# Rescheduling of VectorE and ScalarE work: layer normalisation and the query split in the retention heads, and the silu/scan order in the recurrent branch with the ScalarE waits that go with it

A Trainium2 kernel in raw Bass, reviewed for correctness before it was run.

## The reference

~~~python
import jax, jax.numpy as jnp
from jax import lax
import numpy as np
D_MODEL = 1024
BATCH = 1
SEQ = 512
DEPTH = 2
DEC_BATCH = 8
DEC_SEQ = 8
PAST_LEN = 4096
PAGE_SIZE = 128
N_META = 16
RET_HEADS = 4
RET_DK = 256
RET_DV = 512
RET_QK = RET_HEADS * RET_DK
RET_V = RET_HEADS * RET_DV
CHUNK = 128
ROPE_BASE = 10000.0
LRU_WIDTH = 1536
LRU_BLOCKS = 16
LRU_BLOCK = LRU_WIDTH // LRU_BLOCKS
CONV_W = 4
LRU_C = 8.0
EPS = 1e-6
SPLIT_IDX = (RET_QK,
             2 * RET_QK,
             2 * RET_QK + RET_V,
             2 * RET_QK + 2 * RET_V,
             2 * RET_QK + 2 * RET_V + LRU_WIDTH,
             2 * RET_QK + 2 * RET_V + 2 * LRU_WIDTH,
             2 * RET_QK + 2 * RET_V + 2 * LRU_WIDTH + D_MODEL)
IN_COLS = 2 * RET_QK + 2 * RET_V + 2 * LRU_WIDTH + 2 * D_MODEL
kernel_name = "hybrid_retention_rglru_meta_step"
def rmsnorm(x, g):
    xf = x.astype(jnp.float32)
    y = xf * lax.rsqrt(jnp.mean(xf * xf, axis=-1, keepdims=True) + EPS)
    return (y * g.astype(jnp.float32)).astype(x.dtype)
def rope(x, pos):
    half = x.shape[-1] // 2
    inv = ROPE_BASE ** (-jnp.arange(half, dtype=jnp.float32) / half)
    ang = pos.astype(jnp.float32)[:, None] * inv[None, :]
    cos = jnp.cos(ang)[None, :, None, :]
    sin = jnp.sin(ang)[None, :, None, :]
    xf = x.astype(jnp.float32)
    x1, x2 = xf[..., :half], xf[..., half:]
    return jnp.concatenate([x1 * cos - x2 * sin, x2 * cos + x1 * sin], axis=-1)
def retention_log_gamma():
    return jnp.log1p(-(2.0 ** (-5.0 - jnp.arange(RET_HEADS, dtype=jnp.float32))))
def retention_chunk(q, k, v, S, log_g):
    L = q.shape[1]
    idx = jnp.arange(L, dtype=jnp.float32)
    diff = idx[:, None] - idx[None, :]
    decay = jnp.where((diff >= 0)[None], jnp.exp(log_g[:, None, None] * jnp.maximum(diff, 0.0)[None]), 0.0)
    scores = jnp.einsum('blhd,bmhd->bhlm', q, k) * decay[None]
    inner = jnp.einsum('bhlm,bmhe->blhe', scores, v)
    cross_decay = jnp.exp(log_g[None, :] * (idx[:, None] + 1.0))
    cross = jnp.einsum('blhd,bhde->blhe', q, S) * cross_decay[None, :, :, None]
    state_decay = jnp.exp(log_g[None, :] * (L - 1.0 - idx)[:, None])
    S_new = jnp.exp(log_g * L)[None, :, None, None] * S + jnp.einsum(
        'blhd,blhe->bhde', k * state_decay[None, :, :, None], v)
    return inner + cross, S_new
def retention_prompt(q, k, v, log_g):
    B = q.shape[0]
    S0 = jnp.zeros((B, RET_HEADS, RET_DK, RET_DV), jnp.float32)
    o_meta, S = retention_chunk(q[:, :N_META], k[:, :N_META], v[:, :N_META], S0, log_g)
    def to_chunks(t):
        t = t[:, N_META:]
        n = t.shape[1] // CHUNK
        return t.reshape((B, n, CHUNK) + t.shape[2:]).swapaxes(0, 1)
    def body(S_c, qkv):
        qc, kc, vc = qkv
        o, S_n = retention_chunk(qc, kc, vc, S_c, log_g)
        return S_n, o
    S, o = lax.scan(body, S, (to_chunks(q), to_chunks(k), to_chunks(v)))
    o = o.swapaxes(0, 1).reshape(B, -1, RET_HEADS, RET_DV)
    return jnp.concatenate([o_meta, o], axis=1), S
def group_norm(o, g):
    mu = jnp.mean(o, axis=-1, keepdims=True)
    var = jnp.mean(jnp.square(o - mu), axis=-1, keepdims=True)
    y = (o - mu) * lax.rsqrt(var + EPS)
    B, L = o.shape[0], o.shape[1]
    return y.reshape(B, L, RET_V) * g.astype(jnp.float32)
def causal_conv(xb, buf, w, b):
    L = xb.shape[1]
    xp = jnp.concatenate([buf.astype(xb.dtype), xb], axis=1)
    y = b + sum(xp[:, j:j + L] * w[j] for j in range(CONV_W))
    return y, xp[:, -(CONV_W - 1):]
def rglru(xc, h0, w_r, b_r, w_i, b_i, lam):
    B, L, W = xc.shape
    xf = xc.astype(jnp.float32)
    xblk = xf.reshape(B, L, LRU_BLOCKS, LRU_BLOCK)
    r = jax.nn.sigmoid(jnp.einsum('blnc,ncd->blnd', xblk, w_r.astype(jnp.float32)).reshape(B, L, W) + b_r.astype(jnp.float32))
    i = jax.nn.sigmoid(jnp.einsum('blnc,ncd->blnd', xblk, w_i.astype(jnp.float32)).reshape(B, L, W) + b_i.astype(jnp.float32))
    log_a = -LRU_C * r * jax.nn.softplus(-lam.astype(jnp.float32))
    a = jnp.exp(log_a)
    bterm = jnp.sqrt(-jnp.expm1(2.0 * log_a)) * (i * xf)
    bterm = bterm.at[:, 0].add(a[:, 0] * h0.astype(jnp.float32))
    def comb(left, right):
        a1, b1 = left
        a2, b2 = right
        return a1 * a2, a2 * b1 + b2
    _, h = lax.associative_scan(comb, (a, bterm), axis=1)
    return h, h[:, -1]
def mixer_layer(x, pos, S0, conv_buf, h0, is_prompt, ln_g, w_in, cw, cb, w_r, b_r, w_i, b_i, lam, gn_g, w_a, w_b, w_o):
    B, L, _ = x.shape
    xn = rmsnorm(x, ln_g)
    proj = xn @ w_in
    q, k, v, z_a, x_b, z_b, g_a, g_b = jnp.split(proj, SPLIT_IDX, axis=-1)
    q = rope(q.reshape(B, L, RET_HEADS, RET_DK), pos)
    k = rope(k.reshape(B, L, RET_HEADS, RET_DK), pos) * (RET_DK ** -0.5)
    v = v.reshape(B, L, RET_HEADS, RET_DV).astype(jnp.float32)
    log_g = retention_log_gamma()
    if is_prompt:
        ret, S_new = retention_prompt(q, k, v, log_g)
    else:
        ret, S_new = retention_chunk(q, k, v, S0.astype(jnp.float32), log_g)
    o_a = group_norm(ret, gn_g).astype(x.dtype) * jax.nn.silu(z_a)
    xc, conv_new = causal_conv(x_b, conv_buf, cw, cb)
    h, h_last = rglru(xc, h0, w_r, b_r, w_i, b_i, lam)
    o_b = h.astype(x.dtype) * jax.nn.silu(z_b)
    merged = jax.nn.sigmoid(g_a) * (o_a @ w_a) + jax.nn.sigmoid(g_b) * (o_b @ w_b)
    return x + merged @ w_o, S_new, conv_new, h_last
def setup_inputs(seed: int = 0) -> dict:
    key = jax.random.key(seed)
    ks = jax.random.split(key, 24)
    f32 = jnp.float32
    a0 = jax.random.uniform(ks[12], (DEPTH, LRU_WIDTH), f32, 0.9, 0.999)
    return {
        "x_prompt": jax.random.normal(ks[0], (BATCH, SEQ, D_MODEL), f32),
        "x_sample": jax.random.normal(ks[1], (DEC_BATCH, DEC_SEQ, D_MODEL), f32),
        "state_ret": 0.3 * jax.random.normal(ks[2], (DEPTH, DEC_BATCH, RET_HEADS, RET_DK, RET_DV), f32),
        "state_conv": jax.random.normal(ks[3], (DEPTH, DEC_BATCH, CONV_W - 1, LRU_WIDTH), f32),
        "state_rglru": 0.5 * jax.random.normal(ks[4], (DEPTH, DEC_BATCH, LRU_WIDTH), f32),
        "meta_tokens": jax.random.normal(ks[5], (N_META, D_MODEL), f32),
        "ln_gain": 1.0 + 0.02 * jax.random.normal(ks[6], (DEPTH, D_MODEL), f32),
        "w_in": jax.random.normal(ks[7], (DEPTH, D_MODEL, IN_COLS), f32) * D_MODEL ** -0.5,
        "conv_w": jax.random.normal(ks[8], (DEPTH, CONV_W, LRU_WIDTH), f32) * CONV_W ** -0.5,
        "conv_b": 0.01 * jax.random.normal(ks[9], (DEPTH, LRU_WIDTH), f32),
        "w_r": jax.random.normal(ks[10], (DEPTH, LRU_BLOCKS, LRU_BLOCK, LRU_BLOCK), f32) * LRU_BLOCK ** -0.5,
        "b_r": 0.01 * jax.random.normal(ks[11], (DEPTH, LRU_WIDTH), f32),
        "w_i": jax.random.normal(ks[13], (DEPTH, LRU_BLOCKS, LRU_BLOCK, LRU_BLOCK), f32) * LRU_BLOCK ** -0.5,
        "b_i": 0.01 * jax.random.normal(ks[14], (DEPTH, LRU_WIDTH), f32),
        "lru_lambda": jnp.log(a0) - jnp.log1p(-a0),
        "gn_gain": 1.0 + 0.02 * jax.random.normal(ks[15], (DEPTH, RET_V), f32),
        "w_a": jax.random.normal(ks[16], (DEPTH, RET_V, D_MODEL), f32) * RET_V ** -0.5,
        "w_b": jax.random.normal(ks[17], (DEPTH, LRU_WIDTH, D_MODEL), f32) * LRU_WIDTH ** -0.5,
        "w_o": jax.random.normal(ks[18], (DEPTH, D_MODEL, D_MODEL), f32) * D_MODEL ** -0.5,
        "final_gain": 1.0 + 0.02 * jax.random.normal(ks[19], (D_MODEL,), f32),
    }
def reference(x_prompt, x_sample, state_ret, state_conv, state_rglru, meta_tokens, ln_gain, w_in, conv_w, conv_b,
              w_r, b_r, w_i, b_i, lru_lambda, gn_gain, w_a, w_b, w_o, final_gain):
    B = x_prompt.shape[0]
    meta = jnp.broadcast_to(meta_tokens.astype(x_prompt.dtype)[None], (B, N_META, D_MODEL))
    xp = jnp.concatenate([meta, x_prompt], axis=1)
    pos_p = jnp.arange(xp.shape[1], dtype=jnp.int32)
    xs = x_sample
    pos_s = PAST_LEN + jnp.arange(xs.shape[1], dtype=jnp.int32)
    ret_p, conv_p, h_p, ret_s, conv_s, h_s = [], [], [], [], [], []
    for l in range(DEPTH):
        params = (ln_gain[l], w_in[l], conv_w[l], conv_b[l], w_r[l], b_r[l], w_i[l], b_i[l], lru_lambda[l],
                  gn_gain[l], w_a[l], w_b[l], w_o[l])
        xp, S_pl, c_pl, h_pl = mixer_layer(
            xp, pos_p, None, jnp.zeros((B, CONV_W - 1, LRU_WIDTH), xp.dtype),
            jnp.zeros((B, LRU_WIDTH), jnp.float32), True, *params)
        xs, S_sl, c_sl, h_sl = mixer_layer(
            xs, pos_s, state_ret[l], state_conv[l], state_rglru[l], False, *params)
        ret_p.append(S_pl); conv_p.append(c_pl); h_p.append(h_pl)
        ret_s.append(S_sl); conv_s.append(c_sl); h_s.append(h_sl)
    y_prompt = rmsnorm(xp, final_gain)[:, N_META:]
    y_sample = rmsnorm(xs, final_gain)
    return (y_prompt, y_sample,
            jnp.stack(ret_p), jnp.stack(conv_p), jnp.stack(h_p),
            jnp.stack(ret_s), jnp.stack(conv_s), jnp.stack(h_s))
_drawn_inputs = setup_inputs
def setup_inputs(seed=0):
    import zlib
    import numpy as np
    out = dict(_drawn_inputs(seed))
    spreads = {}
    factors = {'b_r': 23.056, 'b_i': 8.0, 'gn_gain': 6.314, 'final_gain': 8.029}
    for name, (base, spread) in spreads.items():
        noise = np.random.default_rng([zlib.crc32(name.encode()), seed]).standard_normal(out[name].shape)
        drawn = base * np.exp(spread * noise) if base else spread * noise
        out[name] = __import__('jax').numpy.asarray(drawn.astype(out[name].dtype))
    for name, factor in factors.items():
        out[name] = (out[name] * factor).astype(out[name].dtype)
    return out
~~~

## The kernel before

This version passed the check below.

Parts that the change does not touch are left out, as marked.

~~~python
import concourse.bass as bass
from concourse import mybir
from contextlib import ExitStack
import numpy as np
D_MODEL, DEPTH, SEQ, N_META = 1024, 2, 512, 16
DEC_BATCH, DEC_SEQ, PAST_LEN = 8, 8, 4096
HEADS, DK, DV = 4, 256, 512
LRU, LRU_BLOCK, CONV_W, LRU_C = 1536, 96, 4, 8.0
EPS, ROPE_BASE = 1e-6, 10000.0
P = 128
TP = N_META + SEQ
TS = DEC_BATCH * DEC_SEQ
T = TP + TS
HALF = T // 2
HALVES = ((0, HALF), (HALF, T))
KT = D_MODEL // P
LT = LRU // P
GROUPS = 4
TB = 5
TAIL = T - 4 * P
TAILP = TP - 4 * P
BLK = [P, P, P, P, TAIL]
RING = 4
AHEAD = 3
S_RING = 4
PAIRS = ((0, 0), (0, 1), (1, 0), (1, 1), (1, 2), (2, 1), (2, 2))
GATE_ROWS = (((0, 0, 96),), ((0, 96, 128), (1, 0, 64)), ((1, 64, 128), (2, 0, 32)), ((2, 0, 128),))
GATE_RECTS = ((1, 0, 96, 128, 96, 128), (1, 2, 96, 128, 0, 64), (1, 1, 0, 64, 96, 128), (1, 3, 0, 64, 0, 64),
              (2, 3, 64, 128, 64, 128), (2, 5, 64, 128, 0, 32), (2, 4, 0, 32, 64, 128), (2, 6, 0, 32, 0, 32),
              (0, 0, 0, 128, 0, 128), (3, 6, 0, 128, 0, 128))
SCORE_JOBS = (((0, 0, 256, 0),), ((0, 256, 512, 0),), ((1, 0, 384, 0),), ((2, 0, 256, 0),),
              ((3, 0, 128, 0), (4, 0, TAIL, 128)))
KEY_BLOCKS = ((0, 1), (2, 3), (4,))
STACK = 4
QUAD = 32
PAIRED = 2
GROWS = 6
ORDER = (0, 2, 5, 7, 1, 3, 4, 6)
RAW = 4
VALUE_ORDER = (4, 0, 1, 2, 3)
# ... lines 41 to 49 left out
PARTS = len(pieces(0))
SC_OFF = (0, 512, 896, 1152, 1280)
SC_W = 1280 + P
ROWS = 32
XPAD = TP + 3 + DEC_BATCH * (DEC_SEQ + 3)
C_COS, C_SIN = 0, T
C_D4 = 2 * T
C_KD = C_D4 + HEADS * TAIL
C_GQ = C_KD + HEADS * TB
C_G8 = C_GQ + HEADS * DEC_SEQ
C_QT = C_G8 + HEADS
C_ID = C_QT + HEADS * TAILP
C_W = C_ID + P
L_LN, L_GN = 0, KT
L_CW = L_GN + HEADS * 4
L_CB = L_CW + LT * CONV_W
L_BR = L_CB + LT
L_BI = L_BR + LT
L_LAM = L_BI + LT
L_CST = L_LAM + LT
L_H0 = L_CST + LT * DEC_BATCH * 3
L_W = L_H0 + LT * DEC_BATCH
SEQS = 1 + DEC_BATCH
def constants():
# ... lines 74 to 77 left out
    pos = np.concatenate([np.arange(TP), np.tile(PAST_LEN + np.arange(DEC_SEQ), DEC_BATCH)]).astype(np.float32)
# ... lines 79 to 102 left out
class Phase:
    def __init__(self, before, passes, units, jobs):
        ring = [name for name, _ in jobs if name[0] != "apart"]
        self.passes, self.units, self.count = passes, units, len(ring)
        self.job0, self.unit0, self.full0 = before
# ... lines 108 to 121 left out
def phases():
    r = []
    for t in range(4):
        r += halves(("proj", t), 1)
    r += [(("apart", u), 1) for u in range(3)] + [(("v", j), j // 3) for j in range(4)]
    for t in range(8, 11):
        r += halves(("proj", t), 1)
# ... lines 129 to 135 left out
    for g in range(2):
        def apart(which):
            return [(("apart", g, which, gate, n), 0) for gate in range(2) for n in range(2)]
        for t in range(5):
            l += halves(("proj", g, t), 1)
        l += apart(0) + halves(("proj", g, 5), 1) + apart(1)
        for gate in range(2):
            l += halves(("gate", g, 3, gate), 0)
        l += apart(2)
    four = [x for t in range(4) for x in halves(("proj", t), 1)]
    b = []
# ... lines 147 to 156 left out
UNITS = DEPTH * UNITS_LAYER
def trunk(nc, x_in, w_units, gate_w, packs, final_gain, consts, decay, state_ret,
          y_out, ret_p, ret_s, conv_out, h_out):
    f32, f32r = mybir.dt.float32, mybir.dt.float32r
    ALU, ACT = mybir.AluOpType, mybir.ActivationFunctionType
    MUL, ADD, SUB = ALU.mult, ALU.add, ALU.subtract
    ds = bass.ds
    ctx = ExitStack()
    with ctx:
# ... lines 166 to 201 left out
        R = place([("qk", [P, 4, T], f32), ("qk_hi", [P, 4, T], f32r), ("vo", [P, TB * 512], f32),
# ... lines 203 to 258 left out
        x_scr = nc.dram_tensor("x_scr", [DEPTH - 1, P, KT * T], f32, kind="Internal").ap()
        k_scr = nc.dram_tensor("k_scr", [TAIL // 8, STACK, 8, DK], f32, kind="Internal").ap()
        v_scr = nc.dram_tensor("v_scr", [TAIL // 8, STACK, 8, DV], f32, kind="Internal").ap()
        pair = [ctx.enter_context(nc.psum_tensor(f"bank{i}", [P, 2 * 512], f32)) for i in range(RING // 2)]
        pair += [ctx.enter_context(nc.psum_tensor(n, [P, 2 * 512], f32)) for n in ("sums", "last")]
# ... lines 264 to 268 left out
        def sem(name):
            return ctx.enter_context(nc.semaphore(name))
# ... lines 271 to 288 left out
            "vth_ready", "scm_ready", "sch_ready", "zero_ready", "rest_ready", "scr_in", "st_in"))
        v_tail_full, v_tail_ready = sem("v_tail_full"), sem("v_tail_ready")
        zt_ready, ktok_ready, vtok_ready, sc_ready = (sem(n) for n in (
            "zt_ready", "ktok_ready", "vtok_ready", "sc_ready"))
        oraw_ready, o_last_full, var_ready, rsd_ready, on_ready = (sem(n) for n in (
            "oraw_ready", "o_last_full", "var_ready", "rsd_ready", "on_ready"))
        s_in = [sem(f"s_in{i}") for i in range(S_RING)]
        s_out = [sem(f"s_out{i}") for i in range(S_RING)]
        s_upd, sp_ready, sp_out = sem("s_upd"), sem("sp_ready"), sem("sp_out")
        spx_hi, spx_lo, tail_full, tail_ready = sem("spx_hi"), sem("spx_lo"), sem("tail_full"), sem("tail_ready")
        grown_full, grown_free = sem("grown_full"), sem("grown_free")
        oa_ready, oah_ready, oal_ready, r_done, ret_stored = (sem(n) for n in (
            "oa_ready", "oah_ready", "oal_ready", "r_done", "ret_stored"))
        gwh_ready, gwl_ready, xch_ready, xcl_ready = (sem(n) for n in (
            "gwh_ready", "gwl_ready", "xch_ready", "xcl_ready"))
        gw_free, gw_in = sem("gw_free"), [sem("gw_in0"), sem("gw_in1")]
        xb_ready, xc_ready, zlt_ready, i_ready, at_ready, sqrt_ready, ob_ready = (sem(n) for n in (
            "xb_ready", "xc_ready", "zlt_ready", "i_ready", "at_ready", "sqrt_ready", "ob_ready"))
        gate_free, mix_in = sem("gate_free"), [sem("mix_in0"), sem("mix_in1")]
        lru_left = sem("lru_left")
        lru_out, obh_ready, obl_ready = sem("lru_out"), sem("obh_ready"), sem("obl_ready")
        ga_ready, ga_used, gb_ready = sem("ga_ready"), sem("ga_used"), sem("gb_ready")
        mg_ready, mgh_ready, mgl_ready = sem("mg_ready"), sem("mgh_ready"), sem("mgl_ready")
        y_ready, y_stored, passed = sem("y_ready"), sem("y_stored"), sem("passed")
        def wait_job(eng, ph, l, it, name):
            p = PH[ph]
            if p.ends[name]:
                eng.wait_ge(unit_done, l * UNITS_LAYER + it * p.units + (p.unit0 + p.nth[name]))
            else:
                eng.wait_ge(psum_full, l * FULL_LAYER + it * p.full + (p.full0 + p.nth[name]))
        def apart(eng):
            eng.sem_inc(passed, 1)
        def psum_of(ph, name):
            return bank[PH[ph].index[name] % RING]
        def freed(ph, name):
            return bank_free[PH[ph].index[name] % RING]
        def wait_bank(eng, ph, l, it, name):
            p = PH[ph]
            n = p.index[name]
            eng.wait_ge(bank_free[n % RING], l * (JOBS_LAYER // RING) + it * (p.count // RING)
                        + ((p.job0 + n) // RING + 1))
        GROUP = [2] + [4] * DEPTH
        NORM_AT = {1: (0, 1), 2: (2,), 3: (3, 4), 4: (5, 6), 5: (7,)}
        def buffer(n, k):
            return k // 2 % 2 if GROUP[n] == 2 else k % 2
        def added(n, k):
            each = [sum(1 for j in range(KT) if j % g) for g in GROUP]
            return sum(each[:n]) + sum(1 for j in range(k + 1) if j % GROUP[n])
        def is_value(u):
            at = u % UNITS_LAYER
            return at < HEADS * 16 and 4 <= at % 16 < 8
        def arrived(u):
            return 16 * sum(2 if is_value(n) else 1 for n in range(u % RING, u + 1, RING))
        def v_bank(j):
            return psum_of("R", ("v", j)) if j < 4 else v_last
        def split_hi(act, ph, l, it, i):
            p = PH[ph]
            n = i + AHEAD
            if l * UNITS_LAYER + it * p.units + p.unit0 + n >= UNITS:
                return
            act.wait_ge(unit_in[n % RING], arrived(l * UNITS_LAYER + it * p.units + p.unit0 + n))
            act.activation(w_hi[:, n % RING, :], w_raw[:, n % RING, :], ACT.Copy).then_inc(unit_hi, 1)
        def split_lo(dve, ph, l, it, i):
            p = PH[ph]
            n = i + AHEAD
            if l * UNITS_LAYER + it * p.units + p.unit0 + n >= UNITS:
                return
            dve.wait_ge(unit_hi, l * UNITS_LAYER + it * p.units + (p.unit0 + n + 1))
            dve.tensor_tensor(w_lo[:, n % RING, :], w_raw[:, n % RING, :], w_hi[:, n % RING, :].bitcast(f32),
                              SUB).then_inc(unit_lo, 1)
        block = ctx.enter_context(nc.Block())
        @block.sync
        def _(sp):
            def load_x(k):
                sp.dma_start(acc[:, k:k + 2, :].rearrange("p k t -> p (k t)"), x_in[:, k * T:(k + 2) * T])\
                    .then_inc(x_init[k // 2], 16)
            def load_unit(i):
                sp.dma_start(w_raw[:, i, :], w_units[i]).then_inc(unit_in[i], 16)
            sp.dma_start(lp[:, 0:KT], packs[0][:, 0:KT]).then_inc(gain_in, 16)
            load_x(0)
            load_unit(0)
            load_x(2)
            load_x(4)
            load_x(6)
            load_unit(1)
# ... lines 374 to 429 left out
        def _(pool):
# ... lines 431 to 440 left out
            for l in range(0, DEPTH):
# ... lines 442 to 448 left out
                for h in range(0, HEADS):
# ... lines 450 to 465 left out
                    for pair in range(S_RING // PAIRED):
                        pool.wait_ge(s_upd, hh * (DEC_BATCH // PAIRED) + (pair + 1))
                        apart(pool)
                        for n in range(pair * PAIRED, pair * PAIRED + PAIRED):
                            store_state(n)
                        for n in range(pair * PAIRED, pair * PAIRED + PAIRED):
                            pool.wait_ge(s_out[n], (hh * uses(n) + 1) * 16)
                            apart(pool)
                            load_state(n + S_RING)
                    power(slice(0, 4), P, hh * 2 + 1)
                    power(slice(4, 5), P, hh * 2 + 2)
                    for k in range(3):
                        what = (slice(None),) + pieces(l)[k]
                        pool.wait_ge(oah_ready, hh * PARTS + (k + 1))
                        apart(pool)
                        pool.tensor_tensor(oa_lo[what], oa[what], oa_hi[what].bitcast(f32), SUB).then_inc(oapl_ready, 1)
                    pool.dma_start(dec[:, :], decay[ds(h + 1, 1)].rearrange("o p w -> (o p) w")).then_inc(dec_in, 16)
                    pool.wait_ge(sp_ready, hh + 1)
                    apart(pool)
                    dst = ret_p[ds(l, 1), ds(h, 1), :].rearrange("l h (c p) e -> p (l h c) e", c=2)
                    pool.dma_start(dst, Sp[:, :, :]).then_inc(sp_out, 16)
                    for pair in range(S_RING // PAIRED, DEC_BATCH // PAIRED):
                        pool.wait_ge(s_upd, hh * (DEC_BATCH // PAIRED) + (pair + 1))
                        apart(pool)
                        for n in range(pair * PAIRED, pair * PAIRED + PAIRED):
                            store_state(n)
# ... lines 492 to 495 left out
                def load_gates(g):
                    pool.wait_ge(gw_free, l * 6 + (g + 1))
                    apart(pool)
                    src = gate_w[l * GROUPS + g].rearrange("p (a q c) -> p a q c", a=2, q=len(PAIRS))
                    dst = gw[:, g % 2, :, :].rearrange("p a (q c) -> p a q c", q=4)
# ... lines 501 to 506 left out
                def mixes(g):
                    gg = l * GROUPS + g
                    pool.wait_ge(gw_free, l * 6 + g + 2)
                    for tiles_done, parts in ((2, ((0, 0, 96, 128), (0, 1, 0, 96), (1, 1, 64, 128))), (3, ((1, 2, 0, 64),))):
                        for which, ready in enumerate((xch_ready, xcl_ready)):
                            pool.wait_ge(ready, gg * 3 + tiles_done)
                            apart(pool)
                            for to, tile, r0, r1 in parts:
                                mix(g, to, tile, r0, r1, which)
# ... lines 516 to 525 left out
                mixes(3)
                pool.wait_ge(ob_ready, l * LT + LT)
                apart(pool)
                pool.dma_start(xT[:, :, :].rearrange("p k t -> p (k t)"), x_in if l == 0 else x_scr[l - 1])\
                    .then_inc(x_again, 16)
# ... lines 531 to 545 left out
        def _(act):
# ... lines 547 to 586 left out
            for l in range(0, DEPTH):
# ... lines 588 to 594 left out
                for h in range(0, HEADS):
# ... lines 596 to 603 left out
                    for i in range(11):
# ... lines 605 to 613 left out
                        if h == 0:
                            for k in NORM_AT.get(i, ()):
                                norm_hi(k)
                        if i == 2:
# ... lines 618 to 664 left out
                def xb(it, g, t):
                    gg = l * GROUPS + it * 2 + g
                    if t == 0:
                        act.wait_ge(xc_ready, gg * 3 + 1)
                        apart(act)
                    act.activation(xpad[:, t, TP + 3:].rearrange("p (b x) -> p b x", b=DEC_BATCH)[:, :, 0:3],
                                   lp[:, ds(it * (6 * DEC_BATCH * 3) + (L_CST + (g * 3 + t) * DEC_BATCH * 3),
# ... lines 672 to 690 left out
                def high_xc(gg, t):
                    act.wait_ge(xc_ready, gg * 3 + (t + 2))
                    apart(act)
                    act.activation(xc_hi[:, t, :], xc[:, t, :], ACT.Copy).then_inc(xch_ready, 1)
                def tanh_zl(it, g, t):
                    gg = l * GROUPS + it * 2 + g
                    if t < 2 and gg >= 1:
                        act.wait_ge(ob_ready, (gg - 1) * 3 + t + 1)
                        apart(act)
                    elif t == 2 and gg >= 2:
                        act.wait_ge(ob_ready, (gg - 2) * 3 + t + 1)
                        apart(act)
                    for n, (a, b) in enumerate(cut(l)):
                        name = (("proj", g, 3 + t), n)
# ... lines 705 to 707 left out
                def gates(it, g, which):
                    for gate, (dst, bias) in enumerate(((rr, L_BR), (ii, L_BI))):
# ... lines 710 to 712 left out
                        else:
                            name = ("apart", g, which, gate, 1)
                            both = pair[2 + gate]
                        wait_job(act, "L", l, it, name)
                        apart(act)
                        for tile, r0, r1 in GATE_ROWS[which]:
                            ins = act.activation(dst[r0:r1, tile, :].rearrange("p (n t) -> p n t", n=2),
                                                 both[r0:r1, :].rearrange("p (n t) -> p n t", n=2)[:, :, 0:HALF],
                                                 ACT.Sigmoid, bias=lp[r0:r1, ds(it * 6 + (bias + g * 3 + tile), 1)])
                        if which == 3:
                            ins.then_inc(freed("L", (name[0], 0)), 1)
                            act.drain().then_inc(freed("L", name), 1)
                        else:
                            ins.then_inc(gate_free, 1)
                def tanh_g(ph, it, i):
                    for n, (a, b) in enumerate(cut(l)):
                        name = (("proj", i), n)
                        if ph == "GB":
                            act.wait_ge(ga_used, l * 16 + it * 8 + (i * 2 + n + 1))
                        wait_job(act, ph, l, it, name)
                        apart(act)
                        act.activation(sg[:, ds(it * 4 + i, 1), a:b].rearrange("p o t -> p (o t)"),
                                       psum_of(ph, name)[:, 0:b - a], ACT.Tanh, scale=0.5)\
                           .then_inc(freed(ph, name), 1)
                        act.drain().then_inc(ga_ready if ph == "GA" else gb_ready, 1)
                xb(0, 0, 0)
                split_hi(act, "L", l, 0, 0)
                for it in range(0, 2):
                    for g in range(2):
                        gg = l * GROUPS + it * 2 + g
                        xb(it, g, 1)
                        split_hi(act, "L", l, it, g * 6 + 1)
                        act.wait_ge(gw_in[g], (l * 2 + it + 1) * 16 * len(GATE_RECTS))
                        act.activation(gw_hi[:, :, :], gw[:, g, :, :], ACT.Copy).then_inc(gwh_ready, 1)
                        high_xc(gg, 0)
                        xb(it, g, 2)
                        split_hi(act, "L", l, it, g * 6 + 2)
                        high_xc(gg, 1)
                        act.activation(spare[:, :], ones[:, 0:8], ACT.Sigmoid)
                        tanh_zl(it, g, 0)
                        split_hi(act, "L", l, it, g * 6 + 3)
                        tanh_zl(it, g, 1)
                        split_hi(act, "L", l, it, g * 6 + 4)
                        high_xc(gg, 2)
                        gates(it, g, 0)
                        tanh_zl(it, g, 2)
                        gates(it, g, 1)
                        act.drain().then_inc(i_ready, 1)
                        gates(it, g, 3)
                        split_hi(act, "L", l, it, g * 6 + 5)
                        split_hi(act, "L", l, it, g * 6 + 6)
                        gates(it, g, 2)
                        act.drain().then_inc(i_ready, 1)
                        act.sem_inc(gw_free, 1)
                        act.wait_ge(par_ready, l + 1)
                        apart(act)
                        for t in range(3):
                            act.activation(aa[:, t, :], rr[:, t, :], ACT.Exp, scale=lam_nc[:, ds(it * 6 + (g * 3 + t), 1)])
                            act.drain()
                            act.activation(rr[:, t, :], rr[:, t, :], ACT.Tanh, scale=lam_c[:, ds(it * 6 + (g * 3 + t), 1)])\
                               .then_inc(at_ready, 1)
                        if (it, g) != (1, 1):
                            xb(it + g, 1 - g, 0)
                        else:
                            tanh_g("GA", 0, 0)
                        act.drain()
                        for t in range(3):
                            act.activation(rr[:, t, :], rr[:, t, :], ACT.Sqrt).then_inc(sqrt_ready, 1)
                for ph in ("GA", "GB"):
                    if ph == "GB":
                        act.wait_ge(ob_ready, l * LT + LT)
                        for k in range(LT):
                            act.activation(ob_hi[:, k, first:], ob[:, k, first:], ACT.Copy).then_inc(obh_ready, 1)
                    for it in range(0, 2):
                        for i in range(4):
                            if (ph, it, i) != ("GA", 0, 0):
                                tanh_g(ph, it, i)
                                split_hi(act, ph, l, it, i)
                done = 0
                for m in range(KT):
                    if m >= 1:
                        split_hi(act, "B", l, 0, done)
                        done += 1
                    act.wait_ge(mg_ready, l * KT + (m + 1))
                    act.activation(xn_hi[:, m, first:], acc[:, m, first:], ACT.Copy).then_inc(mgh_ready, 1)
                    if m % 2 == 0 or m == KT - 1:
                        split_hi(act, "B", l, 0, done)
                        done += 1
                for it in range(0, 2):
                    for i in range(4):
                        k = it * 4 + i
# ... lines 804 to 830 left out
        def _(dve):
# ... lines 832 to 865 left out
            for l in range(0, DEPTH):
# ... lines 867 to 889 left out
                for h in range(0, HEADS):
# ... lines 891 to 900 left out
                    def grow_four(c):
                        dve.wait_ge(grown_full, hh * GROWS + (4 + c + 1))
                        for s in range(S_RING):
# ... lines 904 to 906 left out
                            if c == 1 and s % PAIRED:
                                dve.drain().then_inc(s_upd, 1)
                    def silu(i, which=(0, 1)):
                        for n in which:
                            a, b = cut(l)[n]
# ... lines 912 to 919 left out
                    for i in range(11):
# ... lines 921 to 941 left out
                                dve.wait_ge(const_in, 32)
                                dve.wait_ge(qz_clear, l + 1)
                                for c in range(2):
                                    for g in range(2):
                                        at = g * (QUAD + DEC_SEQ) + 16
                                        dve.tensor_tensor(
                                            qz[:, c, :].rearrange("p (j r) -> p j r", j=4)[:, :, at:at + DEC_SEQ],
                                            qk[:, c, TP:T].rearrange("p (j r) -> p j r", j=4)
                                            [:, :, g * DEC_SEQ:g * DEC_SEQ + DEC_SEQ],
                                            cst[:, ds(h * DEC_SEQ + C_GQ, DEC_SEQ)].rearrange("p (o t) -> p o t", o=1)
                                            .to_broadcast([P, 4, DEC_SEQ]), MUL)
                                dve.tensor_tensor(qt[:, :, :], qk[:, 0:2, 4 * P:TP],
                                                  cst[:, h * TAILP + C_QT:(h + 1) * TAILP + C_QT]
                                                  .rearrange("p (o t) -> p o t", o=1).to_broadcast([P, 2, TAILP]), MUL)
                            if i % 2:
                                dve.drain().then_inc(qk_ready, 1)
                            if i == 3:
                                dve.wait_ge(ret_stored, hh + 1)
                        elif i == 9:
                            grow(0, 0)
                            silu(i, (0,))
                            grow(0, 1)
                            silu(i, (1,))
                        elif i >= 8:
                            silu(i)
                        if i in (4, 5):
                            for n in ((0, 1), (2,))[i - 4]:
                                dve.wait_ge(kt_full, hh * 3 + n + 1)
                                for j in KEY_BLOCKS[n]:
                                    rows, at = BLK[j], j % 2 * DK
                                    made = dve.tensor_scalar(ktok[0:rows, j, :], kt_bank[n][0:rows, at:at + DK],
                                                             cst[0:rows, ds(h * TB + (C_KD + j), 1)], None, MUL)
                                made.then_inc(kt_free, 1)
                            if i == 5:
                                dve.drain().then_inc(kt_ready, 1)
                        if i == 7:
                            dve.wait_ge(vth_ready, hh * TB + 1)
                            dve.tensor_tensor(vtok_lo[0:TAIL, 4, :], v_last[0:TAIL, :],
                                              vtok_hi[0:TAIL, 4, :].bitcast(f32), SUB).then_inc(v_tail_ready, 1)
                        if i != 9:
                            split_lo(dve, "R", l, h, i)
                        if h == 0:
                            for k in {1: (0, 1), 2: (2,), 3: (3, 4), 4: (5, 6), 5: (7, 8)}.get(i, ()):
                                norm(k)
                        if i == 2:
                            dve.wait_ge(qkh_ready, hh * 2 + 1)
                            dve.tensor_tensor(qt_lo[:, :, :], qt[:, :, :], qt_hi[:, :, :].bitcast(f32), SUB)
                            dve.tensor_tensor(qk_lo[:, 0:2, :], qk[:, 0:2, :], qk_hi[:, 0:2, :].bitcast(f32), SUB)
                        if i == 5:
                            dve.wait_ge(qkh_ready, hh * 2 + 2)
                            dve.tensor_tensor(qk_lo[:, 2:4, :], qk[:, 2:4, :], qk_hi[:, 2:4, :].bitcast(f32), SUB)
                            dve.drain().then_inc(qkl_ready, 1)
                            dve.wait_ge(kth_ready, hh + 1)
                            dve.tensor_tensor(ktok_lo[:, 0:4, :], ktok[:, 0:4, :], ktok_hi[:, 0:4, :].bitcast(f32), SUB)
                            dve.tensor_tensor(ktok_lo[0:TAIL, 4, :], ktok[0:TAIL, 4, :],
                                              ktok_hi[0:TAIL, 4, :].bitcast(f32), SUB)
                            dve.drain().then_inc(ktok_ready, 1)
                        if i == 7:
                            for n, j in enumerate(VALUE_ORDER[1:]):
                                dve.wait_ge(vth_ready, hh * TB + (n + 2))
                                dve.tensor_tensor(vtok_lo[:, j, :], v_bank(j)[:, :], vtok_hi[:, j, :].bitcast(f32),
                                                  SUB).then_inc(freed("R", ("v", j)), 1)
                            dve.drain().then_inc(vtok_ready, 1)
                        if i == 9:
                            grow(1, 0)
                            dve.memset(sc[:, SC_OFF[4]:SC_W], 0.0)
                            dve.drain()
                            dve.wait_ge(dec_in, hh * 16 + 16)
                            for n in range(len(SCORE_JOBS)):
                                name = ("score", n)
                                wait_job(dve, "R", l, h, name)
                                j, a, b, _ = SCORE_JOBS[n][0]
                                made = dve.tensor_tensor(sc[:, SC_OFF[j] + a:SC_OFF[j] + b],
                                                         psum_of("R", name)[:, 0:b - a], dec[:, a:b], MUL)
                                if n < len(SCORE_JOBS) - 1:
                                    made.then_inc(freed("R", name), 1)
                            last, ps = sc[0:TAIL, SC_OFF[4]:SC_W], psum_of("R", name)[:, P:P + TAIL]
                            dve.tensor_tensor(last[:, 0:TAILP], ps[0:TAIL, 0:TAILP],
                                              cst[0:TAIL, ds(h * TAIL + C_D4, TAILP)], MUL)
                            dve.tensor_tensor(
                                last.rearrange("p (j r) -> p j r", j=4)[:, :, 16:32],
                                ps[0:TAIL, TAILP:TAIL].rearrange("p (j r) -> p j r", j=4),
                                cst[0:TAIL, ds(h * TAIL + (C_D4 + TAILP), TS)].rearrange("p (j r) -> p j r", j=4),
                                MUL).then_inc(freed("R", name), 1)
                            dve.drain().then_inc(scm_ready, 1)
                            grow(1, 1)
                            dve.wait_ge(sch_ready, hh + 1)
# ... lines 1029 to 1081 left out
                    dve.tensor_scalar(oa[:, 3, middle:4 * P], ps[:, middle:4 * P], gain, None, MUL)
                    silu(11, (0,))
                    dve.drain()
                    gate(3, first, middle, ps[:, first:middle]).then_inc(freed("R", ("oT", 3)), 1)
# ... lines 1086 to 1100 left out
                    low_oa(4)
                    silu(11, (1,))
                    dve.drain()
                    dve.tensor_tensor(oa[:, 3, middle:], oa[:, 3, middle:], zz[:, 3, middle:], MUL)
# ... lines 1105 to 1153 left out
                def conv(it, g, t):
# ... lines 1155 to 1170 left out
                    dve.scalar_tensor_tensor(xc[:, t, TP:T].rearrange("p (b x) -> p b x", b=DEC_BATCH),
                                             xs[:, :, 3:11], w(3), cs[:, :, 0:8], MUL, ADD).then_inc(xc_ready, 1)
                def silu(it, g, t):
                    gg = l * GROUPS + it * 2 + g
                    for n, (a, b) in enumerate(cut(l)):
# ... lines 1176 to 1197 left out
                def scan(it, g, t):
                    gg, tile = l * GROUPS + it * 2 + g, g * 3 + t
                    dve.drain()
                    dve.wait_ge(sqrt_ready, gg * 3 + (t + 1))
                    dve.tensor_tensor(ii[:, t, :], ii[:, t, :], rr[:, t, :], MUL)
                    firsts = aa[:, t, TP:T].rearrange("p (b x) -> p b x", b=DEC_BATCH)[:, :, 0]
                    b_first = ii[:, t, TP:T].rearrange("p (b x) -> p b x", b=DEC_BATCH)[:, :, 0]
                    dve.tensor_tensor(h_first[:, :], firsts,
                                      lp[:, ds(it * (6 * DEC_BATCH) + (L_H0 + tile * DEC_BATCH), DEC_BATCH)], MUL)
                    dve.drain()
                    dve.tensor_tensor(b_first, b_first, h_first[:, :], ADD)
                    dve.memset(firsts, 0.0)
                    dve.drain()
                    dve.tensor_tensor_scan(rr[:, t, :], aa[:, t, :], ii[:, t, :], 0.0, MUL, ADD)
                    dve.drain()
                    dve.tensor_copy(h_new[:, ds(it * 6 + tile, 1), 0:1].rearrange("p o x -> p (o x)"),
                                    rr[:, t, TP - 1:TP])
                    dve.tensor_copy(h_new[:, ds(it * 6 + tile, 1), 1:].rearrange("p o x -> p (o x)"),
                                    rr[:, t, TP:T].rearrange("p (b x) -> p b x", b=DEC_BATCH)[:, :, 7])
                    dve.scalar_tensor_tensor(ob[:, it * 6 + tile, first:], rr[:, t, first:], 0.5, zl_of(g, t)[:, first:],
                                             MUL, MUL).then_inc(ob_ready, 1)
                split_lo(dve, "L", l, 0, 0)
                for it in range(0, 2):
                    for g in range(2):
                        gg = l * GROUPS + it * 2 + g
                        last = None if (it, g) == (0, 0) else (it - 1 + g, 1 - g)
                        conv(it, g, 0)
                        if last:
                            scan(*last, 0)
                        low_xc(gg, 0)
                        conv(it, g, 1)
                        split_lo(dve, "L", l, it, g * 6 + 1)
                        low_xc(gg, 1)
                        dve.wait_ge(gwh_ready, gg + 1)
                        dve.tensor_tensor(gw_lo[:, :, :], gw[:, g, :, :], gw_hi[:, :, :].bitcast(f32), SUB)\
                           .then_inc(gwl_ready, 1)
                        if last:
                            scan(*last, 1)
                        split_lo(dve, "L", l, it, g * 6 + 2)
                        silu(it, g, 0)
                        conv(it, g, 2)
                        low_xc(gg, 2)
                        if last:
                            scan(*last, 2)
                        silu(it, g, 1)
                        silu(it, g, 2)
                        split_lo(dve, "L", l, it, g * 6 + 3)
                        split_lo(dve, "L", l, it, g * 6 + 4)
                        split_lo(dve, "L", l, it, g * 6 + 5)
                        inputs(it, g)
                scan(1, 1, 0)
                scan(1, 1, 1)
                split_lo(dve, "GA", l, 0, 1)
                scan(1, 1, 2)
                for it in range(0, 2):
                    for i in range(4):
                        if (it, i) not in ((0, 0), (0, 1)):
                            split_lo(dve, "GA", l, it, i)
                        for n, (a, b) in enumerate(cut(l)):
                            dve.wait_ge(ga_ready, l * 16 + it * 8 + (i * 2 + n + 1))
                            at = acc[:, ds(it * 4 + i, 1), a:b].rearrange("p o t -> p (o t)")
                            dve.scalar_tensor_tensor(at, sg[:, ds(it * 4 + i, 1), a:b].rearrange("p o t -> p (o t)"),
                                                     1.0, at, ADD, MUL).then_inc(ga_used, 1)
                dve.drain()
                for k in range(LT):
                    dve.wait_ge(obh_ready, l * LT + (k + 1))
                    dve.tensor_tensor(ob_lo[:, k, first:], ob[:, k, first:], ob_hi[:, k, first:].bitcast(f32), SUB)\
                       .then_inc(obl_ready, 1)
                for it in range(0, 2):
                    for i in range(4):
                        split_lo(dve, "GB", l, it, i)
                dve.wait_ge(gb_ready, l * 16 + 16)
                done = 0
                def low_merged(m):
                    dve.wait_ge(mgh_ready, l * KT + (m + 1))
                    dve.tensor_tensor(xn_lo[:, m, first:], acc[:, m, first:], xn_hi[:, m, first:].bitcast(f32), SUB)\
                       .then_inc(mgl_ready, 1)
                for m in range(KT):
                    for n, (a, b) in enumerate(cut(l)):
                        if n == 1 and m >= 1:
                            split_lo(dve, "B", l, 0, done)
                            done += 1
                        name = (("wb", m), n)
                        wait_job(dve, "B", l, 0, name)
                        dve.scalar_tensor_tensor(sg[:, m, a:b], sg[:, m, a:b], 1.0,
                                                 psum_of("B", name)[:, 0:b - a], ADD, MUL)\
                           .then_inc(freed("B", name), 1)
# ... lines 1285 to 1346 left out
        def _(pe):
# ... lines 1348 to 1408 left out
            for l in range(0, DEPTH):
                for h in range(0, HEADS):
# ... lines 1411 to 1442 left out
                    def values(u):
# ... lines 1444 to 1461 left out
                        if u < 3:
                            done("R", ("apart", u), ins)
                    raw = (xg_hi, xg_lo)
                    if h == 0:
# ... lines 1466 to 1573 left out
                pe.wait_ge(grown_free, (l + 1) * (HEADS * 2 * DEC_BATCH) + 1)
                apart(pe)
                def gates(it, g, which):
                    gg = l * GROUPS + it * 2 + g
# ... lines 1578 to 1580 left out
                    for gate in range(2):
# ... lines 1582 to 1586 left out
                        for n, (a, b) in enumerate(HALVES):
# ... lines 1588 to 1591 left out
                            else:
                                name = ("apart", g, which, gate, n)
                                ps = pair[2 + gate][:, n * 512:n * 512 + HALF]
                            ins = three_of(ps, gw_hi[:, gate, cols], gw_lo[:, gate, cols], x_hi[:, a:b], x_lo[:, a:b],
# ... lines 1596 to 1683 left out
def kernel(**inputs):
# ... lines 1685 to 1713 left out
    for name, v in ins.items():
        v = np.ascontiguousarray(v)
        arrays[f"in_{name}"] = v
        args.append(nc.dram_tensor(f"in_{name}", v.shape, mybir.dt.from_np(v.dtype), kind="ExternalInput").ap())
    for name, shape in outs.items():
        args.append(nc.dram_tensor(f"out_{name}", shape, mybir.dt.float32, kind="ExternalOutput").ap())
# ... lines 1720 to 1729 left out
~~~

## The change

The change moves work so that TensorE waits less. In the first head of each layer, the normalised tiles 3 to 5 are produced one step earlier on both VectorE and ScalarE, and the low half of the query split moves from step 2 to step 4, still ahead of the signal that publishes it. In the recurrent branch, the second silu of a group now precedes the previous group's last scan, so its two PSUM banks go back to TensorE sooner. The ordering that this scan used to give the third gate tile is restored by an explicit ScalarE wait on `ob_ready`.

~~~diff
--- before.py
+++ after.py
@@ -327,9 +327,9 @@
             n = p.index[name]
             eng.wait_ge(bank_free[n % RING], l * (JOBS_LAYER // RING) + it * (p.count // RING)
                         + ((p.job0 + n) // RING + 1))
         GROUP = [2] + [4] * DEPTH
-        NORM_AT = {1: (0, 1), 2: (2,), 3: (3, 4), 4: (5, 6), 5: (7,)}
+        NORM_AT = {1: (0, 1), 2: (2, 3), 3: (4, 5), 4: (6,), 5: (7,)}
         def buffer(n, k):
             return k // 2 % 2 if GROUP[n] == 2 else k % 2
         def added(n, k):
             each = [sum(1 for j in range(KT) if j % g) for g in GROUP]
@@ -757,8 +757,11 @@
                         gates(it, g, 0)
                         tanh_zl(it, g, 2)
                         gates(it, g, 1)
                         act.drain().then_inc(i_ready, 1)
+                        if gg >= 1:
+                            act.wait_ge(ob_ready, gg * 3)
+                            apart(act)
                         gates(it, g, 3)
                         split_hi(act, "L", l, it, g * 6 + 5)
                         split_hi(act, "L", l, it, g * 6 + 6)
                         gates(it, g, 2)
@@ -980,11 +983,11 @@
                                               vtok_hi[0:TAIL, 4, :].bitcast(f32), SUB).then_inc(v_tail_ready, 1)
                         if i != 9:
                             split_lo(dve, "R", l, h, i)
                         if h == 0:
-                            for k in {1: (0, 1), 2: (2,), 3: (3, 4), 4: (5, 6), 5: (7, 8)}.get(i, ()):
+                            for k in {1: (0, 1), 2: (2, 3), 3: (4, 5), 4: (6,), 5: (7, 8)}.get(i, ()):
                                 norm(k)
-                        if i == 2:
+                        if i == 4:
                             dve.wait_ge(qkh_ready, hh * 2 + 1)
                             dve.tensor_tensor(qt_lo[:, :, :], qt[:, :, :], qt_hi[:, :, :].bitcast(f32), SUB)
                             dve.tensor_tensor(qk_lo[:, 0:2, :], qk[:, 0:2, :], qk_hi[:, 0:2, :].bitcast(f32), SUB)
                         if i == 5:
@@ -1236,11 +1239,11 @@
                         split_lo(dve, "L", l, it, g * 6 + 2)
                         silu(it, g, 0)
                         conv(it, g, 2)
                         low_xc(gg, 2)
+                        silu(it, g, 1)
                         if last:
                             scan(*last, 2)
-                        silu(it, g, 1)
                         silu(it, g, 2)
                         split_lo(dve, "L", l, it, g * 6 + 3)
                         split_lo(dve, "L", l, it, g * 6 + 4)
                         split_lo(dve, "L", l, it, g * 6 + 5)
~~~

## The check

The check is the build for the chip, then a run in the instruction-level simulator with its race detector on. The run must end, and the outputs must be finite and agree with the reference within bounds. The ways it can end:

A. it passes
B. a data race: two accesses to the same memory (SBUF, PSUM or DRAM) that nothing orders, a PSUM bank conflict among them
C. a semaphore race: a wait that different increments can meet, or an increment or clear that is not ordered with a wait and can change what the wait sees
D. deadlock or hang: instructions wait on each other for ever, whether the build finds the cycle, the simulator stops, or the run times out
E. NaN or inf turns up in an output or on the way
F. wrong values: finite, but they differ from the reference by more than the check allows
G. a read of memory that was never written or still holds another tile's data, or an access out of bounds
H. the build refuses the kernel: no space, an operand or instruction that the hardware rules do not allow, or a check of the builder such as low-precision accumulation
I. the chip stops the program with an error

## The review, before the run

**Gate tiles against the previous group's scan (highest risk).** `scan(*last, 2)` reads and writes `rr[:, 2]`, `ii[:, 2]` and `aa[:, 2]`. On ScalarE, `gates(it, g, 3)` overwrites `rr` and `ii` of tile 2.
- Each group has 16 ring jobs: six projections in halves, then four gate jobs. Projection 4 is jobs 8 and 9 on banks 0 and 1. The gate-3 jobs are 12 to 15, and the first two reuse banks 0 and 1.
- Before, `silu(it, g, 1)` freed those banks after the scan, so gate 3 was ordered by bank reuse. That edge is gone.
- The replacement is `act.wait_ge(ob_ready, gg * 3)`. Each scan adds one on its last instruction, three per group, so `gg * 3` is reached exactly when `scan(*last, 2)` ends. At l=1, it=g=0 it asks for 12, which layer 0 has already produced.
- `gates` 0 and 1 touch tiles 0 and 1 only. They follow `tanh_zl` 0 and 1, which wait for `(gg - 1) * 3 + t + 1`.
- `gates` 2 also touches tile 2, and the `Exp` into `aa` follows. Both come after the new wait.

**Deadlock at that wait.** VectorE must reach `scan(*last, 2)` with only what ScalarE has already issued.
- `conv` 2 needs `xb` 2, `low_xc` 2 needs `high_xc` 2, and `silu` 1 needs `tanh_zl` 1. All precede the wait in ScalarE order.
- `sqrt_ready` comes from the previous group.
- Its weights come from `split_lo` g*6+1, also earlier. There is no cycle.

**silu moved ahead of the scan.** The silu order 0, 1, 2 is unchanged, so counts against `tanh_zl` hold. The tile-1 gate buffer was last read by `scan(*last, 1)`, earlier on the same engine. The `tanh_zl` waits imply that tile 2 has its own buffer per g. The scan opens with a drain.

**Norm schedule.** ScalarE and VectorE tables agree: (0,1), (2,3), (4,5), (6), then 7, with `norm(8)` last on VectorE. The extra ninth call suggests `norm(k)` finishes the low half of k-1 after `norm_hi(k-1)`.
- On that reading, `norm(3)` needs `norm_hi(2)` in ScalarE step 2, and `norm(5)` needs `norm_hi(4)` in step 3. Each follows its own `norm`, so the handshake advances.
- No tile is produced later than before.

**Query split moved to step 4.** `qt_lo` and `qk_lo[:, 0:2]` still precede step 5's `dve.drain().then_inc(qkl_ready, 1)`, the single increment per head. Inputs `qt` and `qk[:, 0:2]` are not rewritten by the visible step 3 or 4 code. The wait `hh * 2 + 1` is still right if ScalarE has already reached `hh * 2 + 2`.

**Edge lost by that move.** The old step-2 wait also held VectorE until ScalarE had finished the query's high half. Now step 3's rope can overlap it. The rope's visible role is to fill the key tiles, while ScalarE reads query tiles and `qt`. Before step 4 writes `ktok`, `split_lo("R", l, h, 3)` waits for ScalarE's step-3 `split_hi`, which is later in ScalarE order. The exposed window is therefore the step-3 rope alone.

**Other checks.** Shapes, dtypes, allocation and arithmetic are unchanged, so numerics and NaN exposure do not move. `ob_ready` has one incrementing engine, in order. The seven extra waits add only small `passed` increments.

**Least trust.** The step-3 rope's scratch and the norm scratch, whose placement is not shown. Between steps 2 and 3 the pending normalised tile is now 3 instead of 2. If rope scratch shared a norm slot or a query high buffer, it would race or corrupt data. Old step 2 already overlapped ScalarE's query split in later heads, so separate buffers are likely.

Chances: A 83%, B 7%, C 1%, D 5%, E 0.5%, F 2%, G 1%, H 0.3%, I 0.2%.

Forecast: A.

## The result

The version passed the check. It also gave the right result on a Trainium2 chip.

## An earlier try

An earlier version of this change failed with a data race:

~~~text
RaceCondition: Single-core race (core 0)
WRITE(rr_107) without proper synchronization with prior op READ(rr_107) which is DVE instruction #730, but this WRITE is only synchronized with DVE instructions through #722.
Prior Instruction I-5500 : DVE TensorScalarPtr out=[dt.float32@ob_102_set+1184:[[7104, 128], [1, 592]]] in=[dt.float32@rr_107_set+1184:[[1776, 128], [1, 592]], 0.5, dt.float32@zl_106_set+1184:[[1776, 128], [1, 592]]] op0=AluOpType.mult reverse0=False op1=AluOpType.mult reverse1=False apply_transpose=False is_tensor_scalar_addr=False is_scalar_tensor_tensor=True is_tensor_tensor_scan=False negate_second_output=False  update:S[ob_ready]++1
Current Instruction I-2226 : ACT Activation out=[dt.float32@rr_107_set+1184:[[1776, 128], [1, 592]]] in=[dt.float32@bank0_set:[[1024, 128], [512, 2], [1, 296]], dt.float32@lp_57_set+89:[[504, 128], [1, 1]], 1, 0] func=ActivationFunctionType.Sigmoid  update:S[bank_free0]++1
~~~

From that version to this one:

~~~diff
--- before.py
+++ after.py
@@ -752,18 +752,21 @@
                         tanh_zl(it, g, 0)
                         split_hi(act, "L", l, it, g * 6 + 3)
                         tanh_zl(it, g, 1)
                         split_hi(act, "L", l, it, g * 6 + 4)
                         high_xc(gg, 2)
                         gates(it, g, 0)
                         tanh_zl(it, g, 2)
                         gates(it, g, 1)
                         act.drain().then_inc(i_ready, 1)
+                        if gg >= 1:
+                            act.wait_ge(ob_ready, gg * 3)
+                            apart(act)
                         gates(it, g, 3)
                         split_hi(act, "L", l, it, g * 6 + 5)
                         split_hi(act, "L", l, it, g * 6 + 6)
                         gates(it, g, 2)
                         act.drain().then_inc(i_ready, 1)
                         act.sem_inc(gw_free, 1)
                         act.wait_ge(par_ready, l + 1)
                         apart(act)
                         for t in range(3):
~~~

## Which parts matter

Each of these was run through the same check:

- the change without its part at lines 331 to 331 (from `NORM_AT = {1: (0, 1), 2: (2,), 3: (3, 4), 4: (5, 6), 5: (7,)}`) of the kernel before: passed the check
- the change without its part at lines 761 to 761 (from `gates(it, g, 3)`) of the kernel before: failed with a data race ("RaceCondition: Single-core race (core 0) / WRITE(rr_107) without proper synchronization with prior op READ(rr_107) which is DVE instruction #730, but this WRITE is only synchronized with DVE instructions through #722. / Prior Instruction I-5500 : DVE TensorScalarPtr out=[dt.float32@ob_102_set+1184:[[7104, 128], [1, 592]]] in=[dt.float32@rr_107_set+1184:[[1776, 128], [1, 592]], 0.5, dt.float32@zl_106_set+1184:[[1776, 128], [1, 592]]] op0=AluOpType.mult reverse0=False op1=AluOpType.mult reverse1=False apply_transpose=False is_tensor_scalar_addr=False is_sc")
- the change without its part at lines 984 to 986 (from `for k in {1: (0, 1), 2: (2,), 3: (3, 4), 4: (5, 6), 5: (7, 8)}.get(i, `) of the kernel before: deadlocked ("DeadlockException: Deadlock detected! / simulate(): machine quiescent with 39 timeline(s) still parked — deadlock: /   core 0 I-1596: parked on SemWait { wait: SyncWait { sync_type: semaphore, id: 129, ant_name: Some("xnf_ready"), wait_mode: sem_ge_imm, wait_value: Some(4), wait_reg: None }, receive_overhead_ns: 8 }")

## Why

**The third gate tile.** `scan(*last, 2)` ends with a `scalar_tensor_tensor` that reads `rr[:, 2]` and raises `ob_ready`. ScalarE's `gates(it, g, 3)` then overwrites `rr[:, 2]`. Now `act.wait_ge(ob_ready, gg * 3)` orders the two. Each scan adds one, so a group adds three.

The earlier try is this version without that wait, and the run without the part at line 761 is the same code. Both raced. The addresses place the race:
- 1184 is 2 * 592, so `rr` is at tile 2.
- `L_BR` is 84 and the bias is at `lp` column 89. So `it * 6 + g * 3 + 2` is 5, which gives it = 0, g = 1.
- The prior read writes `ob` at +1184, index 2, which is `scan(0, 0, 2)`. The wait there is for 3 in layer 0.

The old order came from bank reuse. A group has 16 ring jobs over four banks. Projection 4 is jobs 8 and 9 on banks 0 and 1, and gate-3 jobs 12 and 13 reuse them. The racing write reads `bank0_set` and raises `bank_free0`, which fits.

Before the change, `silu(it, g, 1)` followed the scan, so freeing those banks implied that the scan was done. After the swap it implies nothing about the scan. A scan has eight instructions besides drains and waits. If those are not numbered, #722 is the last instruction before the scan, which ends at #730.

The second gate uses jobs 14 and 15 on banks 2 and 3. Projection 5 held them before, and `silu(it, g, 2)` still follows the scan. So only the `rr` side lost its order. The silu body is left out, so that part is inferred.

A wait one lower would end at `scan(*last, 1)` and leave the race. One higher would ask for the current group's own scan, which needs `sqrt_ready` from later in ScalarE order, so it should deadlock. Neither was run.

**Norm tables.** With the old VectorE lines kept and the new `NORM_AT`, the run deadlocked with a wait on `xnf_ready` for 4. The printed order explains it if `norm_hi(3)` is that waiter:
- On ScalarE in step 2, `norm_hi(2)` and `norm_hi(3)` come before `if i == 2:`, whose body is left out and presumably raises `qkh_ready`.
- On old VectorE in step 2, `norm(2)` comes first, then `dve.wait_ge(qkh_ready, hh * 2 + 1)`. `norm(3)` follows only in step 3.
- So ScalarE waits for `norm(3)` while VectorE, before `norm(3)`, waits for ScalarE's query signal.

In this version VectorE runs `norm(3)` in step 2, and the query wait sits in step 4. The converse mix, old `NORM_AT` with new VectorE lines, passed. ScalarE may therefore lag the producer here; the tables need not match.

**Query split.** `qt_lo` and `qk_lo[:, 0:2]` in step 4 still precede step 5's `dve.drain().then_inc(qkl_ready, 1)`. Moving them past that point would publish low halves not yet written for that head (not run).

**Not settled.** The part run that deadlocked left out the VectorE norm table and the move to `i == 4` together, so which of the two is enough is open. In old VectorE step 3, `split_lo(dve, "R", l, h, i)`, which waits on `unit_hi`, also stands before `norm(3)`, so the query wait may not be the sole block. Neither the silu swap nor the query move was taken out alone. The engine of I-1596 is not printed.

## On a chip

A simulator pass leaves the chip's own timing open; the result states that this version also gave the right result on a Trainium2 chip, which covers that run. The racing earlier try has no chip run shown. That `ob_ready` marks a finished read rests on the Trainium skill, "PSUM — Partial Sum Buffer", which says that an increment attached to an engine instruction fires on its completion.

## The review in hindsight

The deciding step was right. The review saw that moving `silu(it, g, 1)` ahead of the scan removed a bank-reuse edge ("That edge is gone."). It counted `gg * 3` against three increments per group, then walked ScalarE and VectorE order for a cycle. The race of the version without the wait confirms the edge and the tile.

Its conclusion on the norm tables held, but the treatment was thinner. It noted that "ScalarE and VectorE tables agree" and checked the handshake between `norm` and `norm_hi` and that no tile comes later. It did not bring in `dve.wait_ge(qkh_ready, hh * 2 + 1)`, which stood between `norm(2)` and `norm(3)` in the old VectorE order. By the printed order, that wait explains why new `NORM_AT` with the old VectorE lines deadlocks. The printed order of the two loops, with a guess that ScalarE's `if i == 2:` raises `qkh_ready`, would have shown it. Agreement is also not required, since the old `NORM_AT` with the new VectorE lines passed too.

The intent said that tiles 3 to 5 come one step earlier. Tile 4 stays in step 3; only tiles 3 and 5 move.

The place it trusted least, the step-3 rope and norm scratch, showed no fault in any run.

## What to carry to other kernels

When an instruction that frees a PSUM bank moves ahead of other work, list what the later bank reuse ordered by accident, SBUF tiles included, and make sure that each lost edge is covered again, as here by one wait with a counted value. When a consumer's schedule moves earlier, walk both engines in code order and look for a wait in the producer that stands before the new item and needs something the consumer issues later. A consumer that lags may pass where one that leads deadlocks, so check the two directions separately.
